# A change to a kernel

A Trainium2 kernel in raw Bass. Each change is traced through the code before it is run; then its result is given, and at the end why.

## The inputs

From the reference program:

~~~python
D_MODEL = 1024
BATCH = 1
SEQ = 256
DEPTH = 4
DEC_BATCH = 1
DEC_SEQ = 64
PAST_LEN = 128
CHUNK = 64
N_MIXERS = 3
N_A = (DEPTH + 2) // 3
N_B = (DEPTH + 1) // 3
N_C = DEPTH // 3
NORM_EPS = 1e-6
ROPE_THETA = 500000.0
Q_BLOCK = 128
A_HEADS = 16
A_HEAD_DIM = 64
A_KV_HEADS = 2
A_ROT = A_HEAD_DIM // 4
IDX_HEADS = 8
IDX_DIM = 64
IDX_ROT = IDX_DIM // 4
TOPK_MAX = 256
A_O_Q = A_HEADS * A_HEAD_DIM
A_O_K = A_O_Q + A_KV_HEADS * A_HEAD_DIM
A_O_V = A_O_K + A_KV_HEADS * A_HEAD_DIM
A_O_QI = A_O_V + IDX_HEADS * IDX_DIM
A_O_KI = A_O_QI + IDX_DIM
A_IN = A_O_KI + IDX_HEADS
B_HEAD_DIM = 64
B_HEADS = D_MODEL // B_HEAD_DIM
B_DECAY_LORA = 64
B_ICL_LORA = 64
B_GATE_LORA = 128
B_GN_EPS = 64e-5
C_HEADS = 16
C_NOPE = 64
C_ROPE = 32
C_V = 64
C_Q_RANK = 512
C_KV_RANK = 256
C_IN = C_Q_RANK + C_KV_RANK + C_ROPE
D_FF = 2816
CONV_W = 3
kernel_name = 'hybrid_dsa_rwkv7_mla_convffn_step'
F32 = jnp.float32
~~~

The reference program's inputs, by name, type and shape:

~~~text
x_prompt: float32 [1, 256, 1024]
x_sample: float32 [1, 64, 1024]
cache_a_k: float32 [2, 1, 128, 2, 64]
cache_a_v: float32 [2, 1, 128, 2, 64]
cache_a_idx: float32 [2, 1, 128, 64]
state_b_wkv: float32 [1, 1, 16, 64, 64]
state_b_shift: float32 [1, 1, 1024]
cache_c_latent: float32 [1, 1, 128, 256]
cache_c_rope: float32 [1, 1, 128, 32]
state_ffn_conv: float32 [4, 1, 2, 5632]
n_mix: float32 [4, 1024]
n_ffn: float32 [4, 1024]
n_final: float32 [1024]
a_w_in: float32 [2, 1024, 1864]
a_w_out: float32 [2, 1024, 1024]
b_mu: float32 [1, 6, 1024]
b_w_rkv: float32 [1, 3, 1024, 1024]
b_w0: float32 [1, 1024]
b_w1: float32 [1, 1024, 64]
b_w2: float32 [1, 64, 1024]
b_a0: float32 [1, 1024]
b_a1: float32 [1, 1024, 64]
b_a2: float32 [1, 64, 1024]
b_g1: float32 [1, 1024, 128]
b_g2: float32 [1, 128, 1024]
b_k_k: float32 [1, 1024]
b_k_a: float32 [1, 1024]
b_r_k: float32 [1, 16, 64]
b_ln_w: float32 [1, 1024]
b_ln_b: float32 [1, 1024]
b_w_out: float32 [1, 1024, 1024]
c_w_in: float32 [1, 1024, 800]
c_g_q: float32 [1, 512]
c_g_kv: float32 [1, 256]
c_w_uq: float32 [1, 512, 1536]
c_w_ukv: float32 [1, 256, 2048]
c_w_out: float32 [1, 1024, 1024]
f_w_up: float32 [4, 1024, 5632]
f_w_conv: float32 [4, 3, 5632]
f_b_conv: float32 [4, 5632]
f_w_down: float32 [4, 2816, 1024]
~~~

## The kernel

This version passes the check below. Parts that the changes do not touch are left out, as marked.

~~~python
from contextlib import ExitStack
import numpy as np
import concourse.bass as bass
from concourse import mybir
F32 = mybir.dt.float32
F32R = mybir.dt.float32r
ALU = mybir.AluOpType
ACT = mybir.ActivationFunctionType
D, KD = 1024, 8
SEQ, DEC, PAST = 256, 64, 128
T = DEC + SEQ
KEYS = PAST + T
DEPTH, DFF = 4, 2816
NF = DFF // 128
# ... lines 15 to 21 left out
DECAY = -float(np.exp(np.float32(-0.5)))
# ... lines 23 to 25 left out
VOFF, _n = {}, 0
for _name, _rows in VECS:
    VOFF[_name] = _n
    _n += _rows
NVEC = _n
VGROUPS = -(-NVEC // 128)
# ... lines 32 to 107 left out
        self.kind, self.idx, self.kt, self.w, self.loads, self.chunks = kind, idx, kt, w, loads, chunks
        self.layer = None
def vec_rows(ap):
    names = "abcdef"[:len(ap.shape)]
    flat = ap if len(ap.shape) == 1 else ap.rearrange(f"{' '.join(names)} -> ({' '.join(names)})")
    return flat.rearrange("(r q) -> r q", q=128)
UNITS = ((0, 128), (128, 384), (384, 512), (512, 768), (768, 960))
def build(nc, i_, o_):
# ... lines 116 to 125 left out
    for layer in range(DEPTH):
        mixer, inst = layer % 3, layer // 3
        start = len(slabs)
        if mixer == 0:
            w = i_["a_w_in"][inst]
            begin((layer, "mix"))
# ... lines 132 to 136 left out
                slabs.append(Slab("qi", j, 8, 256, [(0, cols(w, 1280 + 256 * j, 256))], 2))
            for j in range(4):
                slabs.append(Slab("q", j, 8, 256, [(0, cols(w, 256 * j, 256))], 2))
# ... lines 140 to 146 stand in the diff
        else:
            w = i_["c_w_in"][inst]
            begin((layer, "mix"))
# ... lines 150 to 168 left out
    done_after, raw_after, c, r = [], [], 0, [0, 0]
# ... lines 170 to 174 left out
    with ExitStack() as ctx:
        base = [-(-nc.sbuf_base // 64) * 64]
        def at(name, shape, dt, offset):
            return nc.alloc_sbuf_tensor_at(name, shape, dt, offset=offset)
        def size(shape):
            b = 4
            for x in shape[1:]:
                b *= x
            return -(-b // 64) * 64
# ... lines 184 to 187 left out
        def sem(name):
# ... lines 189 to 191 left out
        V = sb("V", [128, VGROUPS * 128])
# ... lines 193 to 196 left out
        x_at = base[0]
        XH = sb("XH", [128, KD, T], F32R)
        XL = sb("XL", [128, KD, T], F32R)
        sq_at = base[0]
        sq = sb("sq", [128, 2, T])
        ssq = sb("ssq", [128, T])
        rms_at = base[0]
        rms = sb("rms", [128, T])
        rstd = sb("rstd", [128, T])
        xn = sb("xn", [128, 2, T])
        uout = sb("uout", [128, 2, 128])
        over = base[0]
        limit = nc.sbuf_usable_end
        def region(start):
            pos = [start]
            def take(name, shape, dt=F32):
                t = at(name, shape, dt, pos[0])
                pos[0] += size(shape)
                assert pos[0] <= limit, (name, pos[0], limit)
                return t
            return take
        def C(name, rows=128):
            o, w = COFF[name]
            return con[0:rows, o:o + w]
        def vcol(name, j):
            return V[:, VOFF[name] + j:VOFF[name] + j + 1]
        take = region(over)
        vrows = take("vrows", [128, VGROUPS, 128])
        xin = take("xin", [128, 3, D])
        take = region(over)
# ... lines 227 to 233 left out
        take = region(over)
# ... lines 235 to 241 left out
        PT = take("PT", [128, 1024])
# ... lines 243 to 247 left out
        take = region(attn_end)
# ... lines 249 to 274 left out
        take = region(attn_end)
# ... lines 276 to 280 left out
        LS3m = at("LS3m", [128, 960], F32, attn_end + size([96, 16, KEYS]) + size([128, 4, D]) + size([96, T]))
        take = region(over)
        CQ = take("CQ", [128, 6, T])
# ... lines 284 to 286 left out
        XHf, XLf = (t[:].rearrange("p k n -> p (k n)") for t in (XH, XL))
        LATH, LATL = (t[:, 4 * T:4 * T + 2 * KEYS].rearrange("p (k n) -> p k n", k=2) for t in (XHf, XLf))
        take = region(over)
# ... lines 290 to 300 stand in the diff
        Dend = take("Dend", [128, KD, 5])
# ... lines 302 to 313 stand in the diff
        SLOT_B, PART_B = 4 * SLOT, 2048
        early, late = raw_at + SLOT_B * OUT0, raw_at + SLOT_B * (1 - OUT0)
        MT, Md, Mo, P0 = (chunk_parts(nm, early + PART_B * z) for z, nm in enumerate(("MT", "Md", "Mo", "P0")))
        N1, N2, N3, IQT = (chunk_parts(nm, late + PART_B * z) for z, nm in enumerate(("N1", "N2", "N3", "IQT")))
        spots = [[raw_at + SLOT_B * (2 * part + (OUT0 if odd else 1 - OUT0)) for part in (1, 2)] for odd in range(2)]
        JJ = [at(f"JJ{par}", [128, 2, PAIRS, 2 * CHUNK], F32, spots[par][0]) for par in range(2)]
        KBt = [at(f"KBt{par}", [128, 2, PAIRS, CHUNK], F32, spots[par][1]) for par in range(2)]
        UV = [at(f"UV{par}", [128, 2, PAIRS, CHUNK], F32, spots[par][1] + 2 * PART_B) for par in range(2)]
        KB = at("KB", [128, PAIRS, 2 * CHUNK], F32, x_at + PART_B)
        SSi = chunk_parts("SSi", sq_at)
        RH, X1, DT, Z0, Z1 = (chunk_parts(nm, over + PART_B * z) for z, nm in enumerate(("RH", "X1", "DT", "Z0", "Z1")))
        HT = chunk_parts("HT", x_at)
# ... lines 326 to 331 left out
        take = region(over + 9 * size([128, KD, T]) + size([128, T]) + size([128, KD, 5]) + size([128, KD]) + size([128, 16]) + size([16, 128]))
        ysum, vsum, yroot, yinv = (take(nm, [128, KD]) for nm in ("ysum", "vsum", "yroot", "yinv"))
        psum = [ctx.enter_context(nc.psum_tensor(f"bank{b}", [128, 512], F32)) for b in range(8)]
        w_raw = [sem("w_raw0"), sem("w_raw1")]
        (w_hi, w_lo, mm_done, con_in, vec_in, x_in, cache_in, stored) = map(
            sem, "w_hi w_lo mm_done con_in vec_in x_in cache_in stored".split())
        (vt_ready, v_copied, xt_ready, x_done, sq_done, ssq_done, ms_done, rms_done, xn_done) = map(
            sem, "vt_ready v_copied xt_ready x_done sq_done ssq_done ms_done rms_done xn_done".split())
        (u_evac, c2_done, hist_done, ust_done, ffn_step, silu_done, g_done, ust_turned, ust_copied) = map(
            sem, "u_evac c2_done hist_done ust_done ffn_step silu_done g_done ust_turned ust_copied".split())
        (tile_evac, perm_done, cos_done, rope_done, turned, turned_in, rows_out, dots_done, relu_done, score_done,
         mask_done, mask_copied) = map(sem, ("tile_evac perm_done cos_done rope_done turned turned_in rows_out dots_done "
                                             "relu_done score_done mask_done mask_copied").split())
        (qk_done, max_done, exp_done, prob_done, pt_turned, pt_act, pt_dve, pv_done, oh_done, ol_done) = map(
            sem, "qk_done max_done exp_done prob_done pt_turned pt_act pt_dve pv_done oh_done ol_done".split())
        rows_turned = sem("rows_turned")
        (swap_done, dve_c, act_c, pool_c, pads_set, y_turned, y_copied, xh_done, rstd_done, u_raw, cosr_done, rows_scaled) = map(
            sem, "swap_done dve_c act_c pool_c pads_set y_turned y_copied xh_done rstd_done u_raw cosr_done rows_scaled".split())
        NORMS = [("in", 8)]
        for layer in range(DEPTH):
# ... lines 352 to 355 left out
        norm_of, k_ = {}, 1
        for layer in range(DEPTH):
# ... lines 358 to 365 left out
        xs_of = {j: s for s, j in enumerate(x_norms)}
# ... lines 367 to 373 left out
        def gain(j, k):
            name, layer = j
            return vcol(name, layer * 8 + k if name != "n_final" else k)
        GAIN = {}
        for layer in range(DEPTH):
            GAIN[norm_of[layer, "mix"]] = ("n_mix", layer)
            GAIN[norm_of[layer, "ffn"]] = ("n_ffn", layer)
        GAIN[norm_final] = ("n_final", 0)
# ... lines 382 to 389 stand in the diff
        (placed, cqn_done, lat_parts, mla_turned, mla_cached, kc_rope, latf_done) = map(
            sem, "placed cqn_done lat_parts mla_turned mla_cached kc_rope latf_done".split())
        CHUNKS = 5
        PREP = ("J0", "J1", "J2", "J3", "T0", "T1", "vt0", "vt1")
# ... lines 394 to 479 left out
        r_, e_, q_, w_ = 0, 0, 0, 0
        for layer in range(DEPTH):
# ... lines 482 to 493 left out
        def _(pool):
# ... lines 495 to 523 left out
            def split_lo(n, first, end):
                pool.wait_ge(w_hi, n + 1)
                pool.wait_ge(w_lo, n)
                w_ = slabs[n].kt * slabs[n].w // 4
                for part in range(first, end):
                    c_ = slice(w_ * part, w_ * part + w_)
                    ins = pool.tensor_tensor(lo[n % 2][:, c_], raw[n % 2][:, c_], hi[n % 2][:, c_].bitcast(F32), ALU.subtract)
                if end == 4:
                    ins.then_inc(w_lo, 1)
            def rope(q, t_count, cos, sin, dst, rows=128):
# ... lines 534 to 536 left out
                c_, s_ = qcos[0:rows, q % 2, :], qsin[0:rows, q % 2, :]
                pool.tensor_tensor(c_, qraw[0:rows, q % 2, :], cos, ALU.mult).then_inc(cos_done, 1)
# ... lines 539 to 541 left out
                pool.tensor_tensor(dst, c_, s_, ALU.add).then_inc(rope_done, 1)
            def ffn(layer):
# ... lines 544 to 550 left out
                pool.wait_ge(rstd_done, norm_of[layer, "ffn"] + 1)
# ... lines 552 to 571 left out
                    for j in range(2):
                        step(i * 2 + j, j, False)
# ... lines 574 to 580 stand in the diff
                                 (L2[0:64, 0, :], i_["b_w2"][0]), (L2[64:128, 0, :], i_["b_a2"][0]), (L2[:, 1, :], i_["b_g2"][0])):
                    pool.dma_start(dst, src).then_inc(lora_in, 16)
# ... lines 583 to 622 stand in the diff
                    if c + 1 < CHUNKS:
                        taken(pool, "mT", c + 1)
# ... lines 625 to 633 left out
            def pool_mla(layer):
                E, Rb, Q = E0[layer], R0[layer], Q0[layer]
                pool.wait_ge(x_done, 8 * xs_of[norm_of[layer, "mix"]] + 8)
# ... lines 637 to 643 left out
                pool.tensor_tensor(qcos[0:96, Rb % 2, :], qraw[0:96, Rb % 2, :], C("cos_c", 96), ALU.mult).then_inc(cos_done, 1)
# ... lines 645 to 657 left out
            for layer in range(DEPTH):
                mixer, inst = layer % 3, layer // 3
                if mixer == 0:
# ... lines 661 to 675 left out
                    for z, (c, n_) in enumerate(TILES):
                        pool.wait_ge(rows_out, ROWS_BEFORE[layer] + z + 1)
                        if z == 0:
                            dst = [o_[q][inst, 0] for q in ("a_k_sample", "a_v_sample", "a_idx_sample")]
# ... lines 680 to 711 left out
        def _(pe):
            ident, ones = C("ident"), C("ones")
            def ready(n):
                pe.wait_ge(w_lo, n + 1)
# ... lines 716 to 718 left out
            def product(out, n, c0, xh, xl, m=128, start=True, stop=True, before=None):
                wh, wl = parts(n)
                kt = slabs[n].kt
                for k in range(kt):
                    if before:
                        before(k)
                    a, b = wh[:, k, c0:c0 + m], wl[:, k, c0:c0 + m]
                    pe.matmul(out, a, xh(k), start=(start and k == 0), stop=False)
                    pe.matmul(out, a, xl(k), start=False, stop=False)
                    last = pe.matmul(out, b, xh(k), start=False, stop=(stop and k == kt - 1))
                last.then_inc(mm_done, 1)
# ... lines 730 to 848 left out
            def dsa(layer):
# ... lines 850 to 903 left out
                for p in range(PAIRS):
# ... lines 905 to 907 left out
                    g = slice(64 * (p // 4), 64 * (p // 4) + 64)
                    values(Q + p, lambda e: (Vc[:, g], Vt[0:64, 0, g], Vt[:, 1, g], Vt[:, 2, g]))
                    if p == 0:
                        project(16)
                mixer_out(layer, lambda k: OH[:, k, :], lambda k: OL[:, k, :], lambda: pe.wait_ge(ol_done, Q + PAIRS))
# ... lines 913 to 952 stand in the diff
                    if z >= 8:
                        taken(pe, *PE_ORDER[z - 8])
                    return bank_of(name, c)
                def col(q):
                    return slice(64 * q, 64 * q + 64)
                def heads(name, c, lhs, rhs, opens=True, closes=True):
                    out = bank_free(name, c) if opens else bank_of(name, c)
                    for q in range(PAIRS):
                        for r_ in HALF:
                            last = pe.matmul(out[r_, col(q)], lhs[r_, q, :], rhs[r_, q, :], start=opens and (closes or q == 0),
                                             stop=closes, skip_group_check=True)
                    last.then_inc(rec_pe if closes else rec_begun, 1)
                def turn_heads(name, c, src):
                    out = bank_free(name, c)
                    for q in range(PAIRS):
                        for r_ in HALF:
                            last = pe.matmul(out[r_, col(q)], src[r_, q, :], ident[r_, r_], start=True, stop=True, skip_group_check=True)
                    last.then_inc(rec_pe, 1)
# ... lines 971 to 975 left out
                def joint(c):
                    pe.wait_ge(kb_done, c + 1)
                    for g in range(2):
                        out = [bank_free(f"J{2 * g + e}", c) for e in range(2)]
                        for q in range(4 * g, 4 * g + 4):
                            for e, r_ in enumerate(HALF):
                                last = pe.matmul(out[e][:, 128 * (q % 4):128 * (q % 4) + 128].rearrange("p (a n) -> p a n", a=2),
                                                 KB[r_, q, :], AR[r_, :, q, 64 * c:64 * c + 64],
                                                 start=True, stop=True, skip_group_check=True)
                                if q % 4 == 3:
                                    last.then_inc(rec_pe, 1)
                def turns(c):
                    out = [bank_free(f"T{e}", c) for e in range(2)]
                    for q in range(PAIRS):
                        for e, r_ in enumerate(HALF):
                            last = pe.transpose(out[e][:, col(q)], KB[r_, q, :], ident[r_, r_])
# ... lines 992 to 994 left out
                    for q in range(PAIRS):
                        for e, r_ in enumerate(HALF):
                            last = pe.transpose(out[e][0:64, col(q)], VV[r_, q, 64 * c:64 * c + 64], ident[r_, r_])
                            if q == PAIRS - 1:
                                last.then_inc(rec_pe, 1)
                def right_values(c):
# ... lines 1001 to 1003 left out
                    for q in range(PAIRS):
                        for e, r_ in enumerate(HALF):
                            last = pe.matmul(out[r_, col(q)], JJ[par][0:64, e, q, 0:64], UV[par][0:64, e, q, :],
# ... lines 1007 to 1015 left out
                def step_u(c):
# ... lines 1017 to 1019 left out
                    for q in range(PAIRS):
                        for e, r_ in enumerate(HALF):
                            last = pe.matmul(out[e][64:128, col(q)], HT[r_, q, :], X1[r_, q, :], start=True, stop=True,
                                             skip_group_check=True)
                            if q == PAIRS - 1:
                                last.then_inc(rec_pe, 1)
                    if c != 1:
                        heads("y", c, of(R, c), Z[c % 2], closes=False)
                def state_and_rows(c):
# ... lines 1029 to 1033 left out
                    for q in range(PAIRS):
                        for e, r_ in enumerate(HALF):
                            last = pe.matmul(out[r_, col(q)], KBt[par][:, e, q, :], UV[par][:, e, q, :], start=True, stop=True,
                                             skip_group_check=True)
                    last.then_inc(rec_pe, 1)
# ... lines 1039 to 1043 left out
                    for q in range(PAIRS):
                        for e, r_ in enumerate(HALF):
                            last = pe.matmul(out[r_, col(q)], JJ[par][:, e, q, 64:128], UV[par][:, e, q, :], start=(c == 1), stop=True,
                                             skip_group_check=True)
                    last.then_inc(rec_pe, 1)
                def state_turn(c):
                    taken(pe, "z", c)
                    turn_heads("zt", c, Z[(c + 1) % 2])
                def rows_turn(c):
# ... lines 1053 to 1061 stand in the diff
                    more = c + 1 < CHUNKS
                    taken(pe, "m", c)
                    heads("m2", c, MT, Md)
# ... lines 1065 to 1212 left out
        def _(act):
            chain = Chain(act, act_c)
            def split_hi(n, n_expr=None, raw_count=None):
                s_ = slabs[n]
                act.wait_ge(w_raw[n % 2], raw_after[n] if raw_count is None else raw_count)
                if n_expr is None:
                    if n >= 2:
                        act.wait_ge(mm_done, done_after[n - 2])
                else:
                    act.wait_ge(mm_done, n_expr)
                w_ = s_.kt * s_.w
                act.activation(hi[n % 2][:, 0:w_], raw[n % 2][:, 0:w_], ACT.Copy).then_inc(w_hi, 1)
# ... lines 1225 to 1338 left out
            def dsa(layer):
# ... lines 1340 to 1342 left out
                done = done_after[s0 - 1] if s0 else 0
                def evac(t):
# ... lines 1345 to 1349 left out
                    if t == 2:
                        dst = WIf[:, :]
                    elif t == 4:
                        dst = VTf[:, :]
                    else:
# ... lines 1355 to 1358 left out
                        dst = qraw[:, r % 2, :]
                    act.copy(dst, psum[q_bank(t)][:, 0:T]).then_inc(tile_evac, 1)
                for t in range(9):
                    evac(t)
                for z, (c, n_) in enumerate(TILES):
# ... lines 1364 to 1368 left out
                    act.copy(WI[0:n_, z, :], b[0:n_, 440:448]).then_inc(rows_out, 1)
# ... lines 1370 to 1382 left out
                for p in range(PAIRS):
# ... lines 1384 to 1389 left out
                    if p == 4:
                        split_hi(s0 + 8)
# ... lines 1392 to 1427 stand in the diff
                def y_squares(c):
                    taken(act, "y", c)
                    act.activation(YS[:, :, :], YC[:, :, :], ACT.Square).then_inc(y_sq, 1)
                def y_roots(c):
                    act.wait_ge(y_var, c + 1)
                    act.activation(yroot[:, :], vsum[:, :], ACT.Sqrt, bias=C("eps")[:, 1:2], scale=1.0 / 64).then_inc(y_root, 1)
                def evac_part(name, c, dst, rows):
                    act.wait_ge(rec_pe, PE_AT[name, c])
                    act.copy(dst, bank(name, c)[rows, :, :]).then_inc(rec_act, 1)
                def turned_parts(c):
                    for e in range(2):
# ... lines 1439 to 1446 stand in the diff
                    if d == 1:
                        evac("rhs", d, RH)
# ... lines 1449 to 1478 left out
            def act_mla(layer):
                s0 = first_slab[layer, "mix"]
                E, Rb, Q = E0[layer], R0[layer], Q0[layer]
                done = done_after[s0 - 1]
                nq, nkv = norm_of[layer, "cq"], norm_of[layer, "ckv"]
                def evac(e_, dst, rows, cols_, b):
                    act.wait_ge(mm_done, done + e_ + 1)
# ... lines 1486 to 1547 left out
        def _(dve):
            chain = Chain(dve, dve_c)
            def split_lo(n, count=None):
                s_ = slabs[n]
                dve.wait_ge(w_hi, n + 1 if count is None else count)
                w_ = s_.kt * s_.w
                dve.tensor_tensor(lo[n % 2][:, 0:w_], raw[n % 2][:, 0:w_], hi[n % 2][:, 0:w_].bitcast(F32),
                                  ALU.subtract).then_inc(w_lo, 1)
# ... lines 1556 to 1673 left out
            def dsa(layer):
# ... lines 1675 to 1730 left out
                for p in range(PAIRS):
# ... lines 1732 to 1739 left out
                    if p == 5:
                        dve.wait_ge(w_lo, s0 + 8)
                        split_lo(s0 + 8)
                mixer_out(layer)
            def dve_rwkv(layer):
                s0 = first_slab[layer, "mix"]
                j = norm_of[layer, "mix"]
                scale_of(j)
                for k in range(KD):
                    ins = dve.scalar_tensor_tensor(out=HN[:, k, :], in0=xT[:, k, :], scalar=gain(GAIN[j], k), in1=rstd[:, :],
                                                   op0=ALU.mult, op1=ALU.mult)
# ... lines 1751 to 1816 stand in the diff
                    dve.wait_ge(rec_pe, PE_AT[name, c])
                    return bank(name, c)
                def masked(name, c, dst, mask):
                    done(dve.tensor_tensor(dst[:, :, :], ready(name, c), over_pairs(mask), ALU.mult))
                def added(name, c, dst, old):
                    done(dve.tensor_tensor(dst[:, :, :], ready(name, c), old[:, :, :], ALU.add))
                def off_and_on(c):
                    b_ = ready("m", c)
# ... lines 1825 to 1829 left out
                def state_step(c):
                    b_, new = ready("z", c), Z[(c + 1) % 2]
                    end = over_rows(Dend[:, :, c])
# ... lines 1833 to 1842 left out
                def variance(c):
                    dve.wait_ge(y_sq, c + 1)
                    dve.tensor_reduce(vsum[:, :], YS[:, :, :], mybir.AxisListType.X, ALU.add).then_inc(y_var, 1)
# ... lines 1846 to 1991 left out
def kernel(**inputs):
# ... lines 1993 to 1995 left out
    arrays, ins, outs = {}, {}, {}
# ... lines 1997 to 1999 left out
        ins[name] = nc.dram_tensor(f"in_{name}", a.shape, F32, kind="ExternalInput").ap()
    arrays["in_const"] = constants()
    ins["const"] = nc.dram_tensor("in_const", arrays["in_const"].shape, F32, kind="ExternalInput").ap()
    for name, shape in _OUTS:
        outs[name] = nc.dram_tensor(f"out_{name}", shape, F32, kind="ExternalOutput").ap()
# ... lines 2005 to 2007 left out
~~~

## The check

Each version is built for the chip and then run in the instruction-level simulator with its race detector on. The run must end, and the outputs must be finite and agree with the reference within bounds. A version can fail by a data race, a semaphore race, a deadlock, NaN or inf, wrong values, a read of memory that it has not written, or a refusal by the build. The simulator fills memory that was never written with NaN and refuses most reads of bytes that still belong to an earlier tile.

## Change 1, to the kernel above

~~~diff
--- before.py
+++ after.py
@@ -140,7 +140,7 @@
             plain("out", layer, i_["a_w_out"][inst], D, 256, 2, 8)
         elif mixer == 1:
             begin((layer, "mix"))
-            for m in range(3):
+            for m in (1, 0, 2):
                 for j in range(4):
                     slabs.append(Slab("rkv", m, 8, 256, [(0, cols(i_["b_w_rkv"][inst, m], 256 * j, 256))], 2))
             plain("out", layer, i_["b_w_out"][inst], D, 256, 2, 8)
@@ -290,11 +290,13 @@
         HN = take("HN", [128, KD, T])
         XX = take("XX", [128, KD, T])
         AR = take("AR", [128, 2, KD, T])
-        MX, R = AR[:, 0, :, :], AR[:, 1, :, :]
+        LW, R = AR[:, 0, :, :], AR[:, 1, :, :]
+        MX = LW
         K = take("K", [128, KD, T])
         A = take("A", [128, KD, T])
         VV = take("VV", [128, KD, T])
-        LW = take("LW", [128, KD, T])
+        over_s = over + 7 * size([128, KD, T])
+        take = region(over_s + size([128, KD, T]))
         G = take("G", [128, KD, T])
         LT = take("LT", [128, T])
         LTg = at("LTg", [128, T], F32, rms_at)
@@ -302,12 +304,11 @@
         onemka = take("onemka", [128, KD])
         sho = take("sho", [128, 16])
         shot = take("shot", [16, 128])
-        x_take = region(x_at)
-        L1 = x_take("L1", [128, KD, 256])
-        L2 = x_take("L2", [128, 2, D])
-        x_take = region(x_at)
-        T1 = x_take("T1", [128, KD, T])
-        T2 = x_take("T2", [128, KD, T])
+        TK = at("TK", [128, 2, T], F32, rms_at)
+        L1 = at("L1", [128, KD, 256], F32, over_s + size([128, KD, T]))
+        L2 = at("L2", [128, 2, D], F32, over_s - size([128, KD, T]))
+        XH2 = at("XH2", [128, KD, T], F32R, over_s - size([128, KD, T]))
+        XL2 = at("XL2", [128, KD, T], F32R, over_s)
         def chunk_parts(name, address):
             return at(name, [128, PAIRS, CHUNK], F32, address)
         OUT0 = first_slab[1, "out"] % 2
@@ -382,8 +383,8 @@
         TILES = ((0, 64), (64, 128), (192, 128))
         (mix_done, rkv_evac, lora_in, lora_mid, lora_act, lora_out, lora_evac, shift_set, shift_turned, shift_out) = map(
             sem, "mix_done rkv_evac lora_in lora_mid lora_act lora_out lora_evac shift_set shift_turned shift_out".split())
-        (lw_done, cc_done, decay_done, lwp_done, prev_done, kk_raw, kk_sq, hs_done, hs_root, bonus_in, bonus_out, rec_ready) = map(
-            sem, "lw_done cc_done decay_done lwp_done prev_done kk_raw kk_sq hs_done hs_root bonus_in bonus_out rec_ready".split())
+        (lora_mix, mix_raw, mix_hi, cc_done, decay_done, kk_sq, hs_done, hs_root, kk_used, gain_done, keys_done, bonus_in, bonus_out) = map(
+            sem, "lora_mix mix_raw mix_hi cc_done decay_done kk_sq hs_done hs_root kk_used gain_done keys_done bonus_in bonus_out".split())
         (state_in, rec_begun, rec_pe, rec_act, rec_dve, kb_done, p0_done, iqt_done, y_sq, y_var, y_root, y_normed, y_parts) = map(
             sem, "state_in rec_begun rec_pe rec_act rec_dve kb_done p0_done iqt_done y_sq y_var y_root y_normed y_parts".split())
         state_stored, gate_done = sem("state_stored"), sem("gate_done")
@@ -574,7 +575,7 @@
                 squares(norm_next(layer))
             def pool_rwkv(layer):
                 s0 = first_slab[layer, "mix"]
-                pool.wait_ge(mm_done, done_after[s0 + 11])
+                pool.wait_ge(x_done, 8 * xs_of[norm_of[layer, "mix"]] + 8)
                 for dst, src in ((L1[:, :, 0:64], i_["b_w1"][0].rearrange("(k p) n -> p k n", p=128)),
                                  (L1[:, :, 64:128], i_["b_a1"][0].rearrange("(k p) n -> p k n", p=128)),
                                  (L1[:, :, 128:256], i_["b_g1"][0].rearrange("(k p) n -> p k n", p=128)),
@@ -583,40 +584,35 @@
                 pool.wait_ge(shift_out, 1)
                 for z, name in enumerate(("b_shift_sample", "b_shift_prompt")):
                     store(o_[name][0, 0].rearrange("(k q) -> k q", q=128), shot[8 * z:8 * z + 8, :])
-                pool.wait_ge(lora_evac, 8)
-                flat = LW[:, :, :].rearrange("p k n -> p (k n)")
-                pool.tensor_scalar(flat, flat, DECAY, None, ALU.mult).then_inc(lw_done, 1)
-                pool.wait_ge(mm_done, done_after[s0 + 11])
+                pool.wait_ge(hs_done, 8)
                 state = i_["state_b_wkv"][0, 0].rearrange("(q e) i j -> e i q j", e=2)
                 for e in range(2):
                     pool.dma_start(SSi[64 * e:64 * e + 64, :, :], state[e]).then_inc(state_in, 16)
-                pool.wait_ge(lora_evac, 24)
-                def gates(k):
-                    pool.wait_ge(bonus_out, k + 1)
-                    chain(pool.tensor_scalar(XX[:, k, :], XX[:, k, :], vcol("b_ln_b", k), None, ALU.add))
-                    pool.tensor_tensor(XX[:, k, :], XX[:, k, :], G[:, k, :], ALU.mult)
-                    return pool.tensor_scalar(G[:, k, :], G[:, k, :], vcol("b_ln_w", k), None, ALU.mult)
+                for m in range(KD):
+                    pool.wait_ge(kk_used, m + 1)
+                    pool.tensor_tensor(A[:, m, :], A[:, m, :], XX[:, m, :], ALU.mult)
+                    pool.wait_ge(gain_done, m + 1)
+                    chain(pool.tensor_tensor(K[:, m, :], K[:, m, :], TK[:, m % 2, :], ALU.mult))
+                    pool.tensor_tensor(K[:, m, :], K[:, m, :], XX[:, m, :], ALU.mult)
+                    pool.wait_ge(rkv_evac, KD + m + 1)
+                    pool.tensor_tensor(R[:, m, :], R[:, m, :], HN[:, m, :], ALU.mult).then_inc(keys_done, 1)
                 def side_by_side(c):
                     if c:
                         pool.wait_ge(rec_pe, PE_AT["T1", c - 1])
                     pool.tensor_copy(KB[:, :, 0:64], K[:, :, 64 * c:64 * c + 64])
                     pool.tensor_copy(KB[:, :, 64:128], A[:, :, 64 * c:64 * c + 64]).then_inc(kb_done, 1)
-                for k in range(4):
-                    gates(k)
                 def plus_eye(dst, src):
                     return pool.tensor_tensor(dst[:, :, :], src[:, :, :], over_pairs("eye"), ALU.add)
                 def state_out(name, src, s_):
                     dst = o_[name][0, 0].rearrange("(q e) i j -> e i q j", e=2)
                     for e in range(2):
                         pool.dma_start(dst[e], src[64 * e:64 * e + 64, :, :]).then_inc(s_, 16)
-                pool.wait_ge(rec_ready, 1)
+                pool.wait_ge(keys_done, KD)
+                pool.wait_ge(mm_done, done_after[s0 + 11])
                 side_by_side(0)
                 taken(pool, "mT", 0)
                 plus_eye(P0, MT).then_inc(p0_done, 1)
                 side_by_side(1)
-                for k in range(4, KD):
-                    ins = gates(k)
-                ins.then_inc(gate_done, 1)
                 for c in range(CHUNKS):
                     taken(pool, "qT", c)
                     plus_eye(IQT, N2).then_inc(iqt_done, 1)
@@ -913,40 +909,54 @@
             def pe_rwkv(layer):
                 s0 = first_slab[layer, "mix"]
                 pe.wait_ge(shift_set, 1)
-                pe.transpose(psum[6][0:16, 0:128], sho[:, :], ident).then_inc(shift_turned, 1)
-                for i in range(24):
-                    n = s0 + i // 2
-                    ready(n)
-                    pe.wait_ge(mix_done, i // 8 + 1)
-                    if i >= 4:
-                        pe.wait_ge(rkv_evac, i - 3)
-                    product(psum[i % 4][:, 0:T], n, 128 * (i % 2), lambda k: XH[:, k, :], lambda k: XL[:, k, :])
+                pe.transpose(psum[3][0:16, 0:128], sho[:, :], ident).then_inc(shift_turned, 1)
                 pe.wait_ge(lora_in, 96)
-                pe.wait_ge(rkv_evac, 24)
                 for a in range(3):
                     r_ = (slice(0, 64), slice(64, 128), slice(0, 128))[a]
                     c_ = (slice(0, 64), slice(64, 128), slice(128, 256))[a]
-                    pe.wait_ge(mix_done, 4 + a)
                     for k in range(KD):
-                        last = pe.matmul(psum[4 + a][r_, 0:T], L1[:, k, c_], MX[:, k, :], start=(k == 0), stop=(k == KD - 1))
+                        pe.wait_ge(lora_mix, KD * a + k + 1)
+                        last = pe.matmul(psum[4 + a][r_, 0:T], L1[:, k, c_], (LW, A, K)[a][:, k, :], start=(k == 0), stop=(k == KD - 1))
                     last.then_inc(lora_mid, 1)
-                    pe.wait_ge(lora_act, a + 1)
-                    for m in range(KD):
-                        i = 8 * a + m
-                        if i >= 4:
-                            pe.wait_ge(lora_evac, i - 3)
-                        pe.matmul(psum[i % 4][:, 0:T], L2[r_, int(a == 2), 128 * m:128 * m + 128], (LTg if a == 2 else LT)[r_, :],
+                def lora_rows(m):
+                    if m == 0:
+                        pe.wait_ge(shift_out, 1)
+                        pe.wait_ge(lora_act, 3)
+                    if m >= 2:
+                        pe.wait_ge(lora_evac, 3 * m - 3)
+                    for a in range(3):
+                        r_ = (slice(0, 64), slice(64, 128), slice(0, 128))[a]
+                        pe.matmul(psum[(2, 5)[m % 2] + a][:, 0:T], L2[r_, int(a == 2), 128 * m:128 * m + 128], (LTg if a == 2 else LT)[r_, :],
                                   start=True, stop=True).then_inc(lora_out, 1)
-                def head_sums(src, base_, wait, free):
-                    for k in range(KD):
-                        wait(k)
-                        free(k)
-                        pe.matmul(psum[k % 4][:, 0:T], C("headsum"), src[:, k, :], start=True, stop=True).then_inc(hs_done, 1)
-                pe.wait_ge(lora_evac, 24)
-                head_sums(XX, 0, lambda k: pe.wait_ge(kk_sq, 1), lambda k: k < 4 or pe.wait_ge(hs_root, k - 3))
-                pe.wait_ge(hs_root, 8)
-                head_sums(XX, 8, lambda k: pe.wait_ge(bonus_in, k + 1), lambda k: k < 4 or pe.wait_ge(bonus_out, k - 3))
-                pe.wait_ge(bonus_out, 8)
+                def key_sums(m):
+                    if m == 0:
+                        pe.wait_ge(lora_evac, 24)
+                    if m >= 2:
+                        pe.wait_ge(hs_root, m - 1)
+                    pe.wait_ge(kk_sq, m + 1)
+                    pe.matmul(psum[2 + m % 2][:, 0:T], C("headsum"), sq[:, m % 2, :], start=True, stop=True).then_inc(hs_done, 1)
+                def bonus_sums(m):
+                    if m >= 2:
+                        pe.wait_ge(bonus_out, m - 1)
+                    pe.wait_ge(bonus_in, m + 1)
+                    pe.matmul(psum[4 + m % 2][:, 0:T], C("headsum"), xn[:, m % 2, :], start=True, stop=True).then_inc(hs_done, 1)
+                sums_at = {13: (0, 1), 14: (2, 3), 15: (4, 5), 16: (6, 7)}
+                bonus_at = {19: (0,), 20: (1,), 21: (2, 3), 22: (4, 5), 23: (6, 7)}
+                for i in range(24):
+                    n, j = s0 + i // 2, i // 8
+                    ready(n)
+                    if i >= 2:
+                        pe.wait_ge(rkv_evac, i - 1)
+                    xh, xl = ((XH, XL), (XH2, XL2), (XH, XL))[j]
+                    product(psum[i % 2][:, 0:T], n, 128 * (i % 2), lambda k: xh[:, k, :], lambda k: xl[:, k, :],
+                            before=(lambda k: pe.wait_ge(mix_done, KD * j + k + 1)) if i % 8 == 0 else None)
+                    if i < 4:
+                        lora_rows(2 * i)
+                        lora_rows(2 * i + 1)
+                    for m in sums_at.get(i, ()):
+                        key_sums(m)
+                    for m in bonus_at.get(i, ()):
+                        bonus_sums(m)
                 HALF = (slice(0, 64), slice(64, 128))
                 def bank_free(name, c):
                     z = PE_AT[name, c] - 1
@@ -1053,9 +1063,13 @@
                     pe.wait_ge(y_normed, c + 1)
                     turn_heads("yt", c, YN)
                 pe.wait_ge(state_in, 32)
+                pe.wait_ge(rkv_evac, 24)
                 turn_heads("s0", 0, SSi)
-                pe.wait_ge(rec_ready, 1)
+                pe.wait_ge(keys_done, KD)
+                pe.wait_ge(rkv_evac, 24)
+                pe.wait_ge(hs_root, KD)
                 key_products(0)
+                pe.wait_ge(bonus_out, KD)
                 joint(0)
                 turns(0)
                 for c in range(CHUNKS):
@@ -1392,36 +1406,101 @@
                 mixer_out(layer)
             def act_rwkv(layer):
                 s0 = first_slab[layer, "mix"]
+                done = done_after[s0 - 1]
+                split_hi(s0 + 1)
                 act.wait_ge(shift_turned, 1)
-                act.copy(shot[:, :], psum[6][0:16, 0:128]).then_inc(shift_out, 1)
-                done = done_after[s0 - 1]
-                for i in range(24):
-                    if i % 2 == 0 and i < 22:
-                        split_hi(s0 + i // 2 + 1)
-                    act.wait_ge(mm_done, done + i + 1)
-                    act.copy((R, K, VV)[i // 8][:, i % 8, :], psum[i % 4][:, 0:T]).then_inc(rkv_evac, 1)
-                for a in range(3):
+                act.copy(shot[:, :], psum[3][0:16, 0:128]).then_inc(shift_out, 1)
+                def high(j, k):
+                    act.wait_ge(mix_raw, KD * j + k + 1)
+                    act.copy((XH, XH2, XH)[j][:, k, :], xn[:, k % 2, :]).then_inc(mix_hi, 1)
+                def highs(j, first, end):
+                    for k in range(first, end):
+                        high(j, k)
+                def middle(a):
                     r_ = (slice(0, 64), slice(64, 128), slice(0, 128))[a]
                     act.wait_ge(lora_mid, a + 1)
                     act.activation((LTg if a == 2 else LT)[r_, :], psum[4 + a][r_, 0:T], (ACT.Tanh, ACT.Copy, ACT.Sigmoid)[a]
                                    ).then_inc(lora_act, 1)
-                    for m in range(KD):
-                        act.wait_ge(lora_out, 8 * a + m + 1)
-                        ps = psum[(8 * a + m) % 4][:, 0:T]
+                def lora_rows(m):
+                    for a in range(3):
+                        act.wait_ge(lora_out, 3 * m + a + 1)
+                        ps = psum[(2, 5)[m % 2] + a][:, 0:T]
                         if a < 2:
                             act.activation((LW, A)[a][:, m, :], ps, ACT.Sigmoid, bias=vcol(("b_w0", "b_a0")[a], m)).then_inc(lora_evac, 1)
                         else:
                             act.copy(G[:, m, :], ps).then_inc(lora_evac, 1)
-                act.wait_ge(cc_done, 1)
-                act.activation(T1[:, :, :], HN[:, :, :], ACT.Exp)
-                act.activation(T2[:, :, :], HN[:, :, :], ACT.Exp, scale=-1.0).then_inc(decay_done, 1)
-                act.wait_ge(lwp_done, 1)
-                act.activation(LW[:, :, :], LW[:, :, :], ACT.Exp).then_inc(prev_done, 1)
-                act.wait_ge(kk_raw, 1)
-                act.activation(XX[:, :, :], MX[:, :, :], ACT.Square).then_inc(kk_sq, 1)
-                for k in range(KD):
-                    act.wait_ge(hs_done, k + 1)
-                    act.activation(XX[:, k, :], psum[k % 4][:, 0:T], ACT.Sqrt).then_inc(hs_root, 1)
+                def tile(i):
+                    act.wait_ge(mm_done, done + i + 1)
+                    act.copy((K, R, VV)[i // 8][:, i % 8, :], psum[i % 2][:, 0:T]).then_inc(rkv_evac, 1)
+                def key_squares(m):
+                    if m >= 2:
+                        act.wait_ge(hs_done, m - 1)
+                    act.wait_ge(rkv_evac, m + 1)
+                    act.activation(sq[:, m % 2, :], K[:, m, :], ACT.Square, scale=vcol("b_k_k", m)).then_inc(kk_sq, 1)
+                def key_roots(m):
+                    act.wait_ge(hs_done, m + 1)
+                    if m >= 2:
+                        act.wait_ge(kk_used, m - 1)
+                    act.activation(xn[:, m % 2, :], psum[2 + m % 2][:, 0:T], ACT.Sqrt).then_inc(hs_root, 1)
+                def key_gain(m):
+                    if m >= 2:
+                        act.wait_ge(keys_done, m - 1)
+                    act.activation(TK[:, m % 2, :], A[:, m, :], ACT.Identity, scale=vcol("b_k_a", m), bias=onemka[:, m:m + 1]).then_inc(gain_done, 1)
+                middle(0)
+                high(0, 0)
+                middle(1)
+                highs(0, 1, 8)
+                middle(2)
+                for i in range(4):
+                    tile(i)
+                    if i % 2:
+                        split_hi(s0 + i // 2 + 2)
+                    lora_rows(2 * i)
+                    lora_rows(2 * i + 1)
+                highs(1, 0, 4)
+                tile(4)
+                highs(1, 4, 8)
+                tile(5)
+                split_hi(s0 + 4)
+                tile(6)
+                tile(7)
+                highs(2, 0, 4)
+                split_hi(s0 + 5)
+                tile(8)
+                highs(2, 4, 8)
+                tile(9)
+                split_hi(s0 + 6)
+                key_squares(0)
+                key_squares(1)
+                tile(10)
+                tile(11)
+                split_hi(s0 + 7)
+                act.wait_ge(cc_done, KD)
+                act.wait_ge(mix_done, 24)
+                chain(act.activation(XX[:, :, :], HN[:, :, :], ACT.Exp, scale=-DECAY))
+                act.activation(HN[:, :, :], HN[:, :, :], ACT.Exp, scale=DECAY).then_inc(decay_done, 1)
+                tile(12)
+                key_gain(0)
+                key_gain(1)
+                tile(13)
+                split_hi(s0 + 8)
+                for i in range(14, 18):
+                    m = 2 * (i - 14)
+                    key_roots(m)
+                    key_roots(m + 1)
+                    if m + 3 < KD:
+                        key_squares(m + 2)
+                        key_squares(m + 3)
+                    tile(i)
+                    if i % 2:
+                        split_hi(s0 + i // 2 + 2)
+                    if m + 3 < KD:
+                        key_gain(m + 2)
+                        key_gain(m + 3)
+                for i in range(18, 24):
+                    tile(i)
+                    if i == 19:
+                        split_hi(s0 + 11)
                 def evac(name, c, dst):
                     act.wait_ge(rec_pe, PE_AT[name, c])
                     act.copy(dst[:, :, :], bank(name, c)).then_inc(rec_act, 1)
@@ -1439,8 +1518,13 @@
                         evac_part(f"T{e}", c, KBt[c % 2][:, e, :, :], slice(0, 128))
                     for e in range(2):
                         evac_part(f"vt{e}", c, UV[c % 2][0:64, e, :, :], slice(0, 64))
+                act.wait_ge(keys_done, KD)
                 evac("s0", 0, Z[0])
                 turned_parts(0)
+                act.wait_ge(bonus_out, KD)
+                for m in range(KD):
+                    ins = act.activation(G[:, m, :], G[:, m, :], ACT.Copy, scale=vcol("b_ln_w", m))
+                ins.then_inc(gate_done, 1)
                 for c in range(CHUNKS):
                     d = c - 1
                     evac("m2", c, N1)
@@ -1751,66 +1835,91 @@
                 chain(ins)
                 dve.tensor_copy(sho[:, 0:8], HN[:, :, 63])
                 dve.tensor_copy(sho[:, 8:16], HN[:, :, T - 1]).then_inc(shift_set, 1)
-                chain(dve.tensor_tensor(XX[:, :, 1:T], HN[:, :, 0:T - 1], HN[:, :, 1:T], ALU.subtract))
+                dve.tensor_tensor(XX[:, :, 1:T], HN[:, :, 0:T - 1], HN[:, :, 1:T], ALU.subtract)
                 dve.tensor_tensor(XX[:, :, 0], V[:, VOFF["state_b_shift"]:VOFF["state_b_shift"] + 8], HN[:, :, 0], ALU.subtract)
                 chain(dve.tensor_scalar(XX[:, :, 64], HN[:, :, 64], -1.0, None, ALU.mult))
-                def mix(mu):
+                ka = V[:, VOFF["b_k_a"]:VOFF["b_k_a"] + 8]
+                dve.tensor_scalar(onemka[:, :], ka, -1.0, 1.0, ALU.mult, ALU.add)
+                def mixed(dst, k, mu):
+                    return dve.scalar_tensor_tensor(out=dst, in0=XX[:, k, :], scalar=vcol("b_mu", 8 * mu + k),
+                                                    in1=HN[:, k, :], op0=ALU.mult, op1=ALU.add)
+                for a, mu in enumerate((1, 4, 5)):
                     for k in range(KD):
-                        ins = dve.scalar_tensor_tensor(out=MX[:, k, :], in0=XX[:, k, :], scalar=vcol("b_mu", 8 * mu + k),
-                                                       in1=HN[:, k, :], op0=ALU.mult, op1=ALU.add)
-                    return ins
-                for m, mu in enumerate((0, 2, 3)):
-                    chain(mix(mu))
-                    if m:
-                        dve.wait_ge(mm_done, done_after[s0 + 4 * m - 1])
-                    chain(dve.tensor_copy(XH[:, :, :], MX[:, :, :]))
-                    dve.tensor_tensor(XL[:, :, :], MX[:, :, :], XH[:, :, :].bitcast(F32), ALU.subtract).then_inc(mix_done, 1)
-                    for n in range(4 * m + 1, 4 * m + 5):
-                        if n < 12:
-                            split_lo(s0 + n)
-                for a, mu in enumerate((1, 4, 5)):
-                    if a:
-                        dve.wait_ge(lora_mid, a)
-                    mix(mu).then_inc(mix_done, 1)
-                dve.wait_ge(lora_mid, 3)
-                dve.wait_ge(rkv_evac, 24)
+                        mixed((LW, A, K)[a][:, k, :], k, mu).then_inc(lora_mix, 1)
+                def mix(j, first, end):
+                    lows = (XL, XL2, XL)[j]
+                    def low(k):
+                        dve.wait_ge(mix_hi, KD * j + k + 1)
+                        dve.tensor_tensor(lows[:, k, :], xn[:, k % 2, :], (XH, XH2, XH)[j][:, k, :].bitcast(F32), ALU.subtract
+                                          ).then_inc(mix_done, 1)
+                    for k in range(first, end):
+                        if k >= first + 2 or (k >= 2 and first):
+                            dve.wait_ge(mix_done, KD * j + k - 1)
+                        mixed(xn[:, k % 2, :], k, (2, 0, 3)[j]).then_inc(mix_raw, 1)
+                        if k > first:
+                            low(k - 1)
+                    low(end - 1)
+                mix(0, 0, 8)
+                split_lo(s0 + 1)
+                split_lo(s0 + 2)
+                dve.wait_ge(lora_out, 24)
+                mix(1, 0, 4)
+                split_lo(s0 + 3)
+                mix(1, 4, 8)
+                split_lo(s0 + 4)
+                dve.wait_ge(mm_done, done_after[s0 + 3])
+                mix(2, 0, 4)
+                split_lo(s0 + 5)
+                mix(2, 4, 8)
+                split_lo(s0 + 6)
+                dve.wait_ge(lora_evac, 24)
+                dve.wait_ge(mix_done, 24)
                 for k in range(KD):
-                    ins = dve.tensor_scalar(MX[:, k, :], K[:, k, :], vcol("b_k_k", k), None, ALU.mult)
-                ins.then_inc(kk_raw, 1)
-                dve.wait_ge(lw_done, 1)
-                for k in range(KD):
-                    ins = dve.tensor_tensor_scan(HN[:, k, :], C("scan_keep"), LW[:, k, :], 0.0, ALU.mult, ALU.add)
-                ins.then_inc(cc_done, 1)
-                dve.wait_ge(cc_done, 1)
-                dve.tensor_tensor(LW[:, :, :], HN[:, :, :], LW[:, :, :], ALU.subtract).then_inc(lwp_done, 1)
-                dve.wait_ge(lora_evac, 16)
-                ka = V[:, VOFF["b_k_a"]:VOFF["b_k_a"] + 8]
-                chain(dve.tensor_scalar(onemka[:, :], ka, -1.0, 1.0, ALU.mult, ALU.add))
-                for k in range(KD):
-                    t = xn[:, k % 2, :]
-                    chain(dve.tensor_scalar(t, A[:, k, :], vcol("b_k_a", k), onemka[:, k:k + 1], ALU.mult, ALU.add))
-                    ins = dve.tensor_tensor(K[:, k, :], K[:, k, :], t, ALU.mult)
-                chain(ins)
-                dve.wait_ge(hs_root, 8)
-                chain(dve.tensor_scalar(XX[:, :, :], XX[:, :, :], 1e-12, None, ALU.max))
-                chain(dve.reciprocal(XX[:, :, :], XX[:, :, :]))
-                chain(dve.tensor_tensor(MX[:, :, :], MX[:, :, :], XX[:, :, :], ALU.mult))
-                for k in range(KD):
-                    dve.scalar_tensor_tensor(out=XX[:, k, :], in0=R[:, k, :], scalar=vcol("b_r_k", k), in1=K[:, k, :],
+                    dve.tensor_tensor_scan(HN[:, k, :], C("scan_keep"), LW[:, k, :], 0.0, ALU.mult, ALU.add).then_inc(cc_done, 1)
+                split_lo(s0 + 7)
+                dve.wait_ge(decay_done, 1)
+                dve.tensor_copy(Dend[:, :, :], HN[:, :, 63:T:64])
+                def chunks(t, a, b):
+                    return t.rearrange("p (c n) -> p c n", n=64)[:, :, a:b]
+                def key_heads(m):
+                    dve.wait_ge(hs_root, m + 1)
+                    t = xn[:, m % 2, :]
+                    chain(dve.tensor_scalar(t, t, 1e-12, None, ALU.max))
+                    chain(dve.reciprocal(t, t))
+                    chain(dve.scalar_tensor_tensor(out=t, in0=K[:, m, :], scalar=vcol("b_k_k", m), in1=t, op0=ALU.mult, op1=ALU.mult))
+                    dve.scalar_tensor_tensor(out=chunks(MX[:, m, :], 1, 64), in0=chunks(t, 1, 64), scalar=-1.0,
+                                             in1=chunks(HN[:, m, :], 0, 63), op0=ALU.mult, op1=ALU.mult)
+                    dve.tensor_scalar(chunks(MX[:, m, :], 0, 1), chunks(t, 0, 1), -1.0, None, ALU.mult)
+                    dve.wait_ge(gain_done, m + 1)
+                    dve.tensor_tensor(A[:, m, :], t, A[:, m, :], ALU.mult).then_inc(kk_used, 1)
+                def bonus_rows(m):
+                    dve.wait_ge(keys_done, m + 1)
+                    if m >= 2:
+                        dve.wait_ge(hs_done, KD + m - 1)
+                    dve.scalar_tensor_tensor(out=xn[:, m % 2, :], in0=R[:, m, :], scalar=vcol("b_r_k", m), in1=K[:, m, :],
                                              op0=ALU.mult, op1=ALU.mult).then_inc(bonus_in, 1)
-                chain(dve.tensor_tensor(A[:, :, :], MX[:, :, :], A[:, :, :], ALU.mult))
-                for k in range(KD):
-                    dve.wait_ge(hs_done, 8 + k + 1)
-                    dve.tensor_tensor(XX[:, k, :], psum[k % 4][:, 0:T], VV[:, k, :], ALU.mult).then_inc(bonus_out, 1)
-                dve.wait_ge(decay_done, 1)
-                dve.tensor_copy(Dend[:, :, :], T1[:, :, 63:T:64])
-                dve.tensor_tensor(A[:, :, :], A[:, :, :], T2[:, :, :], ALU.mult)
-                dve.tensor_tensor(K[:, :, :], K[:, :, :], T2[:, :, :], ALU.mult)
-                dve.tensor_tensor(R[:, :, :], R[:, :, :], T1[:, :, :], ALU.mult)
-                dve.wait_ge(prev_done, 1)
-                f_ = [t[:, :, :].rearrange("p k n -> p (k n)") for t in (MX, LW)]
-                dve.scalar_tensor_tensor(out=f_[0], in0=f_[0], scalar=-1.0, in1=f_[1], op0=ALU.mult, op1=ALU.mult).then_inc(rec_ready, 1)
-                dve.wait_ge(rec_ready, 1)
+                def bonus(m):
+                    dve.wait_ge(hs_done, KD + m + 1)
+                    dve.wait_ge(rkv_evac, 16 + m + 1)
+                    chain(dve.tensor_tensor(XX[:, m, :], psum[4 + m % 2][:, 0:T], VV[:, m, :], ALU.mult))
+                    dve.scalar_tensor_tensor(out=XX[:, m, :], in0=XX[:, m, :], scalar=vcol("b_ln_b", m), in1=G[:, m, :],
+                                             op0=ALU.add, op1=ALU.mult).then_inc(bonus_out, 1)
+                key_heads(0)
+                key_heads(1)
+                split_lo(s0 + 8)
+                key_heads(2)
+                key_heads(3)
+                split_lo(s0 + 9)
+                for m in range(4, 8):
+                    key_heads(m)
+                split_lo(s0 + 10)
+                bonus_rows(0)
+                bonus_rows(1)
+                split_lo(s0 + 11)
+                for m in range(KD):
+                    bonus(m)
+                    if m + 2 < KD:
+                        bonus_rows(m + 2)
                 def done(ins):
                     ins.then_inc(rec_dve, 1)
                 def ready(name, c):
~~~

### Trace

1. Hunks in order, without judgement.
 - Slabs: the `rkv` order becomes `(1, 0, 2)`, so K, R, V.
 - Memory: `LW` and `MX` share `AR[:, 0]`. `TK` sits at `rms_at`. `L1` and `G` share a start, as do `L2`, `XH2` and `VV`. `XL2` takes the slot at `over_s`. T1 and T2 go.
 - Semaphores: new `lora_mix`, `mix_raw`, `mix_hi`, `kk_used`, `gain_done`, `keys_done`; removed `lw_done`, `lwp_done`, `prev_done`, `kk_raw`, `rec_ready`.
 - Pool: loads wait on `x_done`; a wait on `hs_done` precedes the state DMAs; a new loop scales A, K and R.
 - PE: LoRA first, then 24 projection tiles in banks 0 and 1, with LoRA rows, key sums and bonus sums between them.
 - PE and ACT recurrence starts: new waits on `keys_done`, `rkv_evac`, `hs_root`, `bonus_out`.
 - ACT: a hand-ordered interleave of `tile`, `highs`, `key_squares`, `key_roots`, `key_gain`.
 - DVE: mixing per k, scan over the unscaled `LW`, `key_heads`, `bonus_rows`, `bonus`.

2. Do the reordered slabs and the mixes agree? `tile` evacuates `(K, R, VV)[i // 8]` and the mixes use `(2, 0, 3)[j]`. The old code paired R, K, V with 0, 2, 3, so the pairing is preserved.

3. Memory sharing. One `[128, KD, T]` tensor is 8·320·4 = 10240 bytes. HN, XX, AR (two), K, A, VV make seven, so `over_s` is the old LW slot, and `G` keeps its place. L1 is 8192 bytes inside G; G is first written by `lora_rows`, after `lora_out`, which PE raises after all its L1 matmuls. XH2 overwrites L2 in `highs(1, 0, 4)`, after ACT has waited for `lora_out` up to 24. VV is written from tile 16, behind the products that read XH2. These overlaps are ordered. Who used this area in the FFN is left out, so whether the early L1 and L2 loads are safe there cannot be settled here.

4. LoRA banks. Row m uses banks 2, 3, 4 when even and 5, 6, 7 when odd. For m = 2 the wait is `lora_evac` 3, which is row 0's three evacuations; for m = 7 it is 18, rows 0 to 5. The middle results in 4 to 6 are released by `lora_act` 3, and the turned shift in bank 3 by `shift_out`. No gap appears.

5. Mix pipeline. For j = 0, k = 2, DVE waits `mix_done` 1, from `low(0)`, which itself waited `mix_hi` 1. So slot 0 of `xn` is free of both readers. With first = 4, k = 4 waits KD·j + 3, and lows up to 3 have been issued, so it is reachable. `highs(2, ...)` overwrites XH after ACT met tile 7, and DVE overwrites XL after `done_after[s0 + 3]`. This part advances.

6. Does removing `chain` around the first XX subtraction expose anything? Column 64 is written again by a later DVE instruction, while the readers come after the chain on that last write. The two writes are on one strict FIFO queue and column 0 is separate. Whether the detector objects to that pair of DVE writes is not shown, and the Trainium skill does not say; this remains a minor doubt.

7. Decay arithmetic. The scan now sums the sigmoid, and ACT applies `scale=-DECAY` into XX, then `scale=DECAY` into HN, chained. HN is the old T1 and XX the old T2. In `key_heads`, columns 1 to 63 of each chunk use HN columns 0 to 62 and column 0 uses factor 1, which equals the old exclusive exponential. The formula holds.

8. Slab splitting. `split_hi(s0 + 4)` needs slab s0 + 2, tiles 4 and 5, and follows `tile(5)`. `split_hi(s0 + 8)` follows `tile(13)`. In the loop, i = 15 gives s0 + 9 and i = 17 gives s0 + 10. Each required tile has been reached.

9. Key pipeline on ACT, PE, DVE and Pool, by hand. ACT issues `key_squares(0)` and `key_squares(1)` after `tile(9)`, so `kk_sq` = 2. PE after product 13 runs `key_sums(0)` and `key_sums(1)`, so `hs_done` = 2. ACT issues `key_gain(0)` and `key_gain(1)` after `tile(12)`, with no `keys_done` wait as m < 2, so `gain_done` = 2.
 At i = 14, m = 0: `key_roots(0)`, `key_roots(1)`, `key_squares(2)`, `key_squares(3)`, `tile(14)`, then `key_gain(2)`. `hs_root` = 2 and `kk_sq` = 4. PE after product 14 runs sums 2 and 3, waiting `hs_root` 1 and 2, so `hs_done` = 4.

10. What does `key_gain(2)` need? The line is `if m >= 2: act.wait_ge(keys_done, m - 1)`, so `keys_done` ≥ 1. In the printed lines its only increment is in the Pool loop: `pool.tensor_tensor(R[:, m, :], R[:, m, :], HN[:, m, :], ALU.mult).then_inc(keys_done, 1)`. Its other inputs for m = 0 are present: DVE `key_heads(0)` has `hs_root` 1 and `gain_done` 1, giving `kk_used` 1, and `rkv_evac` ≥ 9 is long met.

11. Can Pool reach that loop? Before it stands `pool.wait_ge(hs_done, 8)`, guarding `SSi`, which overlays `sq`. Pool's stream takes that wait before the DMAs and the loop. So `keys_done` 1 requires `hs_done` 8, all eight key sums.
 Sums 4 and 5 on PE are placed after product 15 and wait `kk_sq` 5 and 6. Those come from `key_squares(4)` and `key_squares(5)`, which ACT issues in the trip i = 15, after `key_gain(2)` of i = 14. ACT's queue is strict FIFO, as the Trainium skill's PSUM page states, so they cannot overtake.

12. Could `hs_done` reach 8 otherwise? The only other increment is `bonus_sums`, first placed at i = 19 on PE, after sums 4 to 7. PE stays at `key_sums(4)` with `hs_done` = 4. DVE runs `key_heads(1)` and then `key_heads(2)`, which waits `hs_root` 3, from an ACT `key_roots(2)` in trip i = 15. The cycle is ACT on `keys_done` 1, Pool on `hs_done` 8, PE on `kk_sq` 5, and back to ACT. No timing opens it.

13. Remaining places briefly. The later waits (`bonus_out`, `hs_root` KD, `gate_done`) all lie beyond the stuck point. Bonus reuse of banks 4 and 5 is guarded by `bonus_out`, but is never reached.

14. Weighing. The cycle of steps 10 to 12 occurs on every schedule, with counts that are plain in the printed lines. The early loads and the unchained XX write are only possible faults and could be reported earlier if the detector objected. The forecast is that layer 1 stops with ACT at `key_gain(2)`, Pool at `hs_done` 8 and PE at `key_sums(4)`, so the run will not end.

Verdict before the run: it deadlocks (chance of passing: 3 in 100).

### Result

The version failed with a data race.

~~~text
RaceCondition: Single-core race (core 0)
WRITE(XX_118) without proper synchronization with prior op WRITE(XX_118) which is DVE instruction #517, but this WRITE is only synchronized with DVE instructions through #514.
Prior Instruction I-13661 : DVE TensorTensor out=[dt.float32@XX_118_set+1:[[2560, 128], [320, 8], [1, 319]]] in=[dt.float32@HN_117_set:[[2560, 128], [320, 8], [1, 319]], dt.float32@HN_117_set+1:[[2560, 128], [320, 8], [1, 319]]] op=AluOpType.subtract 
Current Instruction I-13663 : DVE TensorScalarPtr out=[dt.float32@XX_118_set+64:[[2560, 128], [320, 8]]] in=[dt.float32@HN_117_set+64:[[2560, 128], [320, 8]], -1] op0=AluOpType.mult reverse0=False op1=AluOpType.bypass reverse1=False apply_transpose=False is_tensor_scalar_addr=False is_scalar_tensor_tensor=False is_tensor_tensor_scan=False negate_second_output=False  update:S[dve_c]++1
~~~

## Trying a fix

Step 6 raised this pair: the message's I-13661 writes columns 1 to 319 of XX, I-13663 rewrites column 64, synchronised only through #514, not #517. Restoring the dropped chain supplies the missing wait before it. Steps 10 to 12 hold: Pool's state loads must also move behind its keys_done loop.

~~~diff
--- before.py
+++ after.py
@@ -585,8 +585,4 @@
                 for z, name in enumerate(("b_shift_sample", "b_shift_prompt")):
                     store(o_[name][0, 0].rearrange("(k q) -> k q", q=128), shot[8 * z:8 * z + 8, :])
-                pool.wait_ge(hs_done, 8)
-                state = i_["state_b_wkv"][0, 0].rearrange("(q e) i j -> e i q j", e=2)
-                for e in range(2):
-                    pool.dma_start(SSi[64 * e:64 * e + 64, :, :], state[e]).then_inc(state_in, 16)
                 for m in range(KD):
                     pool.wait_ge(kk_used, m + 1)
@@ -597,4 +593,8 @@
                     pool.wait_ge(rkv_evac, KD + m + 1)
                     pool.tensor_tensor(R[:, m, :], R[:, m, :], HN[:, m, :], ALU.mult).then_inc(keys_done, 1)
+                pool.wait_ge(hs_done, 8)
+                state = i_["state_b_wkv"][0, 0].rearrange("(q e) i j -> e i q j", e=2)
+                for e in range(2):
+                    pool.dma_start(SSi[64 * e:64 * e + 64, :, :], state[e]).then_inc(state_in, 16)
                 def side_by_side(c):
                     if c:
@@ -1836,5 +1836,5 @@
                 dve.tensor_copy(sho[:, 0:8], HN[:, :, 63])
                 dve.tensor_copy(sho[:, 8:16], HN[:, :, T - 1]).then_inc(shift_set, 1)
-                dve.tensor_tensor(XX[:, :, 1:T], HN[:, :, 0:T - 1], HN[:, :, 1:T], ALU.subtract)
+                chain(dve.tensor_tensor(XX[:, :, 1:T], HN[:, :, 0:T - 1], HN[:, :, 1:T], ALU.subtract))
                 dve.tensor_tensor(XX[:, :, 0], V[:, VOFF["state_b_shift"]:VOFF["state_b_shift"] + 8], HN[:, :, 0], ALU.subtract)
                 chain(dve.tensor_scalar(XX[:, :, 64], HN[:, :, 64], -1.0, None, ALU.mult))
~~~

The chain completes the wide XX write before column 64 is rewritten. With the state loads after the loop, keys_done 1 needs only kk_used 1, gain_done 1 and rkv_evac 9, so key_gain(2) and then key_squares(4) proceed; hs_done 8 still guards sq before SSi overwrites it. PE needs state_in only after tile 23. Left-out bank orders and FFN overlays under the early L1 and L2 loads may still hide a race, but the printed counts all close. Chance of passing: 72 in 100.

The patched version failed with a data race.

~~~text
RaceCondition: Single-core race (core 0)
WRITE(xn_64) without proper synchronization with prior op READ(xn_64) which is DVE instruction #578, but this WRITE is only synchronized with DVE instructions through #577.
Prior Instruction I-13755 : DVE TensorTensor wait:S[mix_hi]>=15 out=[dt.float32r@XL2_134_set+1920:[[2560, 128], [1, 320]]] in=[dt.float32@xn_64_set:[[640, 128], [1, 320]], dt.float32@XH2_133_set+1920:[[2560, 128], [1, 320]]] op=AluOpType.subtract  update:S[mix_done]++1
[cut]
~~~

### A second try, on top of the first

The run shows that the XX pair of the first try is closed; a fault it hid now shows, and the deadlock repair is not reached. The message is cut before the current instruction. Prior read #578 is `low(6)` of j = 1: mix_hi 15 is 8 + 6 + 1, and offset 1920 is 6 times 320. The next write of xn slot 0 is `mixed` of `mix(2, 0, 4)`, k = 0. The change's condition skips the wait for k = 0 and 1, and `done_after[s0 + 3]` covers only products of j = 0. They need mix_done 15 and 16, so the wait must hold from the third row on. The same slip stands at `bonus_rows(1)`: it overwrites slot 1, which `key_heads(7)` reads last, behind keys_done 2 only. One kk_used KD wait covers it.

~~~diff
--- before.py
+++ after.py
@@ -1854,5 +1854,5 @@
                                           ).then_inc(mix_done, 1)
                     for k in range(first, end):
-                        if k >= first + 2 or (k >= 2 and first):
+                        if KD * j + k >= 2:
                             dve.wait_ge(mix_done, KD * j + k - 1)
                         mixed(xn[:, k % 2, :], k, (2, 0, 3)[j]).then_inc(mix_raw, 1)
@@ -1914,4 +1914,5 @@
                     key_heads(m)
                 split_lo(s0 + 10)
+                dve.wait_ge(kk_used, KD)
                 bonus_rows(0)
                 bonus_rows(1)
~~~

Before row k of pass j, KD * j + k - 1 lows have already been issued, so every new mix_done wait is reachable and names exactly the last reader of that slot. kk_used KD counts only earlier DVE instructions, so it cannot block either. The traced key pipeline closes with the moved state loads. What remains is unprinted: the recurrence's bank order around bonus_out and the overlays of YC, YS and YN could still hide another race. Chance of passing: 70 in 100.

The patched version passed the check.

The pass confirms the restored `chain` and the `mix_done` wait, each aimed at a reported race, and shows that the patched version, not run on a chip, ends. The moved loads and `kk_used` were not tested alone. The patch cures the faults; the state loads now follow the whole Pool loop, and at j = 1 the new waits repeat what `lora_out` 24 covers. The first try looked for further races only in left-out lines; the next one lay in printed lines, where row 16 lacked a wait for `mix_done` 15. Closed counts show that waits can be met, not that every reuse has one.

## Why change 1 failed

The rule comes from the messages: a later DVE write needs a wait that covers the earlier DVE write of the same bytes, directly or through another engine, or an explicit drain between them, and queue order does not count. The passing kernel's `chain` was that wait, so restoring it is a real ordering. The body of `Chain` is left out; that it waits is inferred from the `dve_c` count it carries and from the first message being gone once it was restored.

The second message gives the same rule for a write after a read: a slot that DVE reads last may be rewritten by DVE only behind a wait that covers that read, or an explicit drain, even though one engine does both.

On a chip the harm is unclear. The Trainium skill's Vector engine page measures same-engine read-after-write as unsafe and says the next operation normally starts after the pipe empties, but it measures no write after write. If the order failed, column 64 would hold the difference instead of the negated value.

The trace in hindsight. Step 6 went wrong. It found the exact pair, "Column 64 is written again by a later DVE instruction", then left it as "a minor doubt" because both writes are "on one strict FIFO queue". Queue order was taken for completion order, though the removed `chain` had put a semaphore between the two writes.

Step 14 then ranked a hang in layer 1's projections above a race met earlier in DVE's stream. The cycle of steps 10 to 12 follows from the printed counts, but no run reached it; the patched version breaks it by finishing the Pool loop before the wait. Step 12 names PE's wait wrongly: in `key_sums(4)` the first unmet wait is `hs_root` 3, ahead of `kk_sq` 5. ACT raises both in trip i = 15, so the cycle stands.

Step 5 tried only j = 0 and first = 4, and concluded "This part advances". It never tried the first two rows of a later pass. At j = 1, `dve.wait_ge(lora_out, 24)` covers the earlier `low` reads, because PE meets `mix_done` 8 before it raises that count. At j = 2 nothing printed does, and the second run stopped there.

Step 13 also passed over the reuse of `xn` after `key_heads`. The chains inside `key_heads(7)` cover slot 0 for `bonus_rows(0)`, but no printed wait covered slot 1 for `bonus_rows(1)`. That gap follows from the code; no run reported it.

To carry over. When a change drops a `chain` between two DVE instructions, intersect the bytes they touch, and treat any overlap in which one of them writes, and which no wait covers directly or through another engine and no explicit drain separates, as a race for this checker even on one queue. Place such a race before a later deadlock by its position in the stream. For a slot reused across passes, test the first rows of every pass against the last reader of the pass before.
